# A change to a kernel

A Trainium2 kernel in Tile. Each change is traced through the code before it is run; then its result is given, and at the end why.

## The inputs

From the reference program:

~~~python
D_MODEL = 2048
BATCH = 1
SEQ = 256
DEPTH = 2
MEM_LEN = 256
EPS = 1e-6
ROPE_THETA = 10000.0
POOL_WINDOWS = (2, 4, 8, 16)
POOL_GROUPS = len(POOL_WINDOWS)
POOL_GC = D_MODEL // POOL_GROUPS
N_HEADS = 16
HEAD_DIM = D_MODEL // N_HEADS
IDX_HEADS = 16
IDX_DIM = 64
TOPK_MAX = 256
Q_BLOCK = 128
X_HEADS = 4
X_HEAD_DIM = 128
FFN_HIDDEN = ((8 * D_MODEL + 3 * 256 - 1) // (3 * 256)) * 256
ATTN_SPLITS = (N_HEADS * HEAD_DIM, HEAD_DIM, HEAD_DIM, IDX_HEADS * IDX_DIM, IDX_DIM, IDX_HEADS)
ATTN_IN = sum(ATTN_SPLITS)
N_POOL_LAYERS = (DEPTH + 1) // 2
N_ATTN_LAYERS = DEPTH // 2
HEAD_DIM_2 = 64
HALF_DIM = HEAD_DIM_2 // 2
N_MIXERS = 4
N_HEADS_PER_MIXER = 8
MIX_WIDTH = N_MIXERS * N_HEADS_PER_MIXER * HEAD_DIM_2
IN_COLS = 4 * MIX_WIDTH + N_HEADS_PER_MIXER
N_QK_NORMED = 3
RMS_EPS = 1e-6
DILATED_SEGMENTS = ((128, 1), (512, 4), (2048, 16))
MOBA_BLOCK = 256
MOBA_TOPK = 3
MOBA_Q_CHUNK = 64
NEG = -1e30
SCALE = HEAD_DIM_2 ** -0.5
_drawn_inputs = setup_inputs
def setup_inputs(seed=0):
    out = dict(first_inputs(seed))
    for name, value in second_inputs(seed + 1).items():
        if name != "x":
            out[name + "_2"] = value
    return out
def setup_inputs(seed=0):
    import zlib
    import numpy as np
    out = dict(_drawn_inputs(seed))
    spreads = {}
    factors = {'norm_xattn': 7.207,
     'norm_memory': 5.672,
     'norm_gain_2': 4.979,
     'q_norm_gain_2': 8.0,
     'k_norm_gain_2': 8.0}
    for name, (base, spread) in spreads.items():
        noise = np.random.default_rng([zlib.crc32(name.encode()), seed]).standard_normal(out[name].shape)
        drawn = base * np.exp(spread * noise) if base else spread * noise
        out[name] = jnp.asarray(drawn.astype(out[name].dtype))
    for name, factor in factors.items():
        out[name] = (out[name] * factor).astype(out[name].dtype)
    return out
~~~

## The kernel

This version passes the check below. Parts that the changes do not touch are left out, as marked.

~~~python
from contextlib import ExitStack
import numpy as np
import concourse.bacc as bacc
import concourse.bass as bass
import concourse.tile as tile
from concourse import mybir
from concourse.bass_utils import run_bass_kernel_spmd
F32 = mybir.dt.float32
F32R = mybir.dt.float32r
I32 = mybir.dt.int32
AF = mybir.ActivationFunctionType
OP = mybir.AluOpType
AX = mybir.AxisListType
S = 256
D = 2048
KC = 16
# ... lines 17 to 20 left out
RAW_BUFS, HL_BUFS = 4, 4
STAGES = ("pool", "x0", "f0", "dsa", "x1", "f1", "b0", "b1")
G_MIX, G_XA, G_FFN, G_MEM, G_FIN, G_2, G_PS = 0, 2, 4, 6, 7, 8, 10
C_ID, C_COLS, N_C1 = 0, 1, 2
C_CAUS, N_CD = 0, 3
# ... lines 26 to 28 left out
def _plan():
    p = []
    st = set(STAGES)
# ... lines 32 to 44 left out
    def ffn(i):
        h = 0
        for n in HB_PARTS:
            for j in range(h, h + n):
                p.append((("fg", i, j), 2048))
                p.append((("fu", i, j), 2048))
            for m in range(16):
                p.append((("fo", i, h, m), n * 128))
            h += n
    def dsa():
        p.append((("dki",), 1280))
        for j in range(8):
            p.append((("dqi", j), 2048))
        p.append((("dk",), 2048))
        p.append((("dv",), 2048))
        for j in range(16):
            p.append((("dq", j), 2048))
        for part in range(2):
            for j in range(8):
                p.append((("do", part, j), 2048))
    def blk(i):
        for j in range(16):
            p.append((("bg", i, j), 2048))
        p.append((("bf", i), 128))
        for m in (0, 2, 1, 3):
            for k in ("bq", "bk", "bv"):
                for j in range(4):
                    p.append(((k, i, m, j), 2048))
        for m in range(16):
            p.append((("bo", i, m), 12 * 128))
        for j in range(4):
            p.append((("bo2", i, j), 2048))
# ... lines 77 to 80 left out
    if "pool" in st:
        for g in range(4):
            p.append((("pw", g), 2048))
    if "x0" in st:
        xatt(0)
    if "f0" in st:
        ffn(0)
    if "dsa" in st:
        dsa()
    if "x1" in st:
        xatt(1)
    if "f1" in st:
        ffn(1)
    if "b0" in st:
        blk(0)
    if "b1" in st:
        blk(1)
    return p
class Net:
    def __init__(self, ctx, tc, A):
# ... lines 101 to 113 stand in the diff
            return A["w_" + k][key[1], key[2]]
        if k == "pw":
            return A["w_pw"][key[1]]
        if k == "fg":
            return A["w_fi"][key[1], key[2]]
        if k == "fu":
            return A["w_fi"][key[1], 44 + key[2]]
        if k == "fo":
            _, i, h, m = key
            n = dict(zip((0, 16, 32), HB_PARTS))[h]
            return A["w_fo"][i, m][:, h * 128:(h + n) * 128]
        if k in ("dki", "dk", "dv"):
            return A["w_" + k]
        if k in ("dqi", "dq"):
            return A["w_" + k][key[1]]
        if k == "do":
            return A["w_do"][key[1], key[2]]
        if k == "bg":
            return A["w_bg"][key[1], key[2]]
        if k == "bf":
            return A["w_bf"][key[1]]
        if k in ("bv", "bq", "bk"):
            return A["w_" + k][key[1], key[2], key[3]]
        if k == "bo":
            return A["w_bo"][key[1], key[2]]
        if k == "bo2":
            return A["w_bo2"][key[1], key[2]]
        raise KeyError(key)
    def _dma_to(self, n):
        while self.nd < min(n, len(self.plan)):
            key, o, f = self.plan[self.nd]
            t = self.wpool.tile([128, TF], F32, name="wraw", bufs=RAW_BUFS)
            self.nc.sync.dma_start(t[:, :f], self._wap(key)[:, o:o + f])
            self.raw[self.nd] = t
            self.nd += 1
# ... lines 149 to 170 stand in the diff
        return (*self.curt, o % tf)
    BUFS = {"t": 8, "fs2": 2, "P": 4, "PT": 3, "sq2": 4, "ny": 4, "rx": 4, "rot": 1, "QK": 3, "V2": 2}
    def tmp(self, tag="t", shape=(128, 256), dt=F32):
        pool = self.tpool if tag == "t" or shape[-1] <= 16 else self.ph
        return pool.tile(list(shape), dt, name=tag, tag=tag, bufs=self.BUFS.get(tag, 3))
    def hb(self, c, dt=F32R):
        return self.big.tile([128, 512], dt, name=f"hb{c}", tag=f"hb{c}", bufs=1)
    def ps(self, name):
        return self.psum.tile([128, 512], F32, name=name, tag=name, bufs={"mm": 3, "s": 2, "t": 2, "o": 1}[name])
# ... lines 180 to 185 stand in the diff
            except StopIteration:
                self.gens.remove(g)
        if self.feed is not None:
            self.feed()
    def drain(self):
        while self.gens:
            self.tick()
# ... lines 193 to 198 stand in the diff
            hi, lo, o = self.w(key, off + i * 128)
            nc.tensor.matmul(ps, hi[:, o:o + 128], x, start=(i == 0), stop=False, skip_group_check=True)
            nc.tensor.matmul(ps[:, 256:512], lo[:, o:o + 128], x[:, 0:256], start=False,
# ... lines 202 to 207 stand in the diff
        for i, x in enumerate(xs):
            hi, lo, o = self.w(key, off + i * 128)
            p = ps[:, 0:256]
            nc.tensor.matmul(p, hi[:, o:o + 128], x[:, 0:256], start=(first and i == 0), stop=False)
            nc.tensor.matmul(p, hi[:, o:o + 128], x[:, 256:512], start=False, stop=False)
# ... lines 213 to 218 stand in the diff
            nc.tensor.matmul(ps[0:n, :], hi[:, o:o + n], x, start=(i == 0), stop=False, skip_group_check=True)
            nc.tensor.matmul(ps[0:n, 256:512], lo[:, o:o + n], x[:, 0:256], start=False,
# ... lines 221 to 226 stand in the diff
            wh, wl = hi[:, o:o + n], lo[:, o:o + n]
            for b in range(2):
                xh, xl = x[:, b * 128:b * 128 + 128], x[:, 256 + b * 128:256 + b * 128 + 128]
# ... lines 230 to 235 stand in the diff
        else:
            self.evq.append(fn)
            try:
                next(self.stat)
            except StopIteration:
                self.stat = None
# ... lines 242 to 244 left out
    def summed(self, ps, n=128):
        nc = self.nc
        b = self.tmp()
        nc.scalar.activation(b[0:n], ps[0:n, 256:512], AF.Copy)
        t = self.tmp()
        nc.vector.tensor_add(t[0:n], ps[0:n, 0:256], b[0:n])
        return t[0:n]
    def scaled(self, ps, R, out, n=128):
        self.nc.gpsimd.tensor_tensor(out, self.summed(ps, n), R[0:n], op=OP.mult)
    def unit(self, key, xs, fn):
# ... lines 255 to 269 stand in the diff
        if fast:
            nc.scalar.activation(q, src, AF.Square)
        else:
            nc.gpsimd.tensor_tensor(q, src, src, op=OP.mult)
        if not first:
            nc.gpsimd.tensor_tensor(acc, acc, q, op=OP.add)
    def rsqrt(self, y, v, n):
        nc = self.nc
        h = self.tmp("rsh", (128, n))
        i = self.tmp("rsi", (128, n), I32)
        t = self.tmp("rst", (128, n))
        nc.vector.tensor_scalar(h, v, -0.5, None, op0=OP.mult)
        nc.vector.tensor_scalar(i, v.bitcast(I32), 1, None, op0=OP.arith_shift_right)
        nc.vector.tensor_scalar(y.bitcast(I32), i, -1.0, float(0x5F3759DF), op0=OP.mult, op1=OP.add)
        for _ in range(4):
            nc.vector.tensor_mul(t, y, y)
            nc.vector.tensor_mul(t, t, h)
            nc.vector.scalar_tensor_tensor(y, t, 1.5, y, op0=OP.add, op1=OP.mult)
# ... lines 288 to 293 left out
    def bcast(self, out, r):
# ... lines 295 to 299 left out
        nc.scalar.activation(out, p[:, 0:256], AF.Copy)
    def norm_gen(self, acc, Rn, Rb):
        p = self.rowsum(acc)
        v = self.tmp("rsv", (128, 2))
        self.nc.vector.tensor_scalar(v, p, 1.0 / D, EPS, op0=OP.mult, op1=OP.add)
        self.rsqrt(Rn, v, 2)
        yield
        self.bcast(Rb, Rn)
    def norm2_gen(self, acc, acc2, Rn, Rb, X1b):
# ... lines 309 to 313 left out
        nc.vector.tensor_scalar(v, p, 1.0 / D, EPS, op0=OP.mult, op1=OP.add)
        self.rsqrt(r1, v, 2)
        p = self.rowsum(acc2)
# ... lines 317 to 319 left out
        nc.vector.tensor_scalar(v, v, 1.0, EPS, op0=OP.mult, op1=OP.add)
        self.rsqrt(r2, v, 2)
        nc.vector.tensor_mul(Rn, r1, r2)
        yield
        self.bcast(Rb, Rn)
        self.bcast(X1b, r1)
    def gain(self, n, c):
        return self.gains[:, n * 16 + c:n * 16 + c + 1]
    def prep(self, nxt, m, fast=False):
        if nxt is None:
            return
        x = self.XT[:, m, :]
        if nxt == "out":
            if m % 4 == 3:
# ... lines 334 to 352 stand in the diff
            self.stat = self.norm2_gen(self.acc, self.acc2, self.Rn, self.Rb, self.X1b)
        else:
            self.stat = self.norm_gen(self.acc, self.Rn, self.Rb)
    def resid(self, ps, m, nxt):
        nc = self.nc
# ... lines 358 to 360 left out
        self.prep(nxt, m)
    def resid_m(self, ps, m, nxt):
        x = self.XT[:, m, :]
        self.nc.vector.tensor_add(x, ps[:, 0:256], x)
        self.prep(nxt, m, True)
    QB = ((0, 128), (128, 384))
    def scores(self, fill, mask=None, maskr=None):
        nc = self.nc
        s = self.ps("s")
        P = self.tmp("P", (128, 384))
        fill(s)
        src = s
        if mask is not None:
            nc.vector.tensor_add(P, s[:, 0:384], mask)
            src = P
        nm = self.tmp("nm", (128, 2))
        sums = self.tmp("sums", (128, 2))
        for b, (lo, hi) in enumerate(self.QB):
            nc.vector.tensor_reduce(nm[:, b:b + 1], src[:, lo:hi], axis=AX.X, op=OP.max, negate=True)
            nc.scalar.activation(P[:, lo:hi], src[:, lo:hi], AF.Exp, bias=nm[:, b:b + 1], scale=1.0,
                                 accum_out=sums[:, b:b + 1])
        return P, sums
    def normed(self, ps):
        nc = self.nc
        P, sums = ps
        rec = self.tmp("rec", (128, 2))
        nc.vector.reciprocal(rec, sums)
        for b, (lo, hi) in enumerate(self.QB):
            nc.vector.tensor_scalar(P[:, lo:hi], P[:, lo:hi], rec[:, b:b + 1], None, op0=OP.mult)
        return P
    def turned(self, P):
        nc = self.nc
        pt = self.ps("t")
        for c in (0, 128, 256):
            nc.tensor.transpose(pt[:, c:c + 128], P[:, c:c + 128], self.ident())
        PT = self.tmp("PT", (128, 384))
        nc.scalar.activation(PT, pt[:, 0:384], AF.Copy)
        return PT
    def weighted(self, outs, Vs, PTs):
        nc = self.nc
        for o, V, PT in zip(outs, Vs, PTs):
            nc.tensor.matmul(o, V(0), PT[:, 0:256], start=True, stop=False, skip_group_check=True)
        for o, V, PT in zip(outs, Vs, PTs):
            nc.tensor.matmul(o[:, 128:256], V(1), PT[:, 256:384], start=False, stop=True, skip_group_check=True)
    def pair_gen(self, fills, Vs, outs, done, mask=None):
        a = self.scores(fills[0], mask)
        yield
        P0 = self.normed(a)
        a = self.scores(fills[1], mask)
        yield
        T0 = self.turned(P0)
        P1 = self.normed(a)
        yield
        T1 = self.turned(P1)
        yield
        o = outs()
        self.weighted(o, Vs, (T0, T1))
        done(o)
    def mem_prep(self, mload):
# ... lines 420 to 433 stand in the diff
        nc = self.nc
        KT = self.kvp[i].tile([128, 4, 256], F32, name=f"KT{i}")
        self.KT[i] = KT
        def ev(ps, j):
            nc.vector.scalar_tensor_tensor(KT[:, j, :], self.summed(ps), 128.0 ** -0.5, self.Mb, op0=OP.mult,
                                           op1=OP.mult)
        for j in range(4):
            self.unit(("xk", i, j), self.M, lambda ps, j=j: ev(ps, j))
    def kv_v(self, i, stat=None):
# ... lines 443 to 446 left out
        for j in range(4):
            self.mm_n(pp, ("xv", i, j), self.M[4 * j:4 * j + 4], 512, j == 0, j == 3)
            if stat is not None and j >= 2:
                next(stat, None)
            self.tick()
        for b in range(2):
            nc.vector.tensor_scalar(VN[:, b, :], pp[b], self.Mn[:, b:b + 1], None, op0=OP.mult)
    def pool_gen(self, pm):
# ... lines 455 to 462 stand in the diff
        yield
        for g in range(4):
            win = 2 << g
            for hf in range(2):
                c0 = 4 * g + 2 * hf
                h = cur = pm.tile([128, 2, 272], F32, name="pc", tag="pc", bufs=4)
                nc.vector.memset(cur[:, :, 0:16], 0.0)
                nc.gpsimd.tensor_tensor(cur[:, :, 16:272], self.XT[:, c0:c0 + 2, :],
                                        self.Rb[:, None, :].to_broadcast([128, 2, 256]), op=OP.mult)
# ... lines 472 to 476 left out
                while sh < win:
                    nx = pm.tile([128, 2, 272], F32, name="pc", tag="pc", bufs=4)
                    if 2 * sh < win:
                        nc.vector.memset(nx[:, :, 0:16], 0.0)
                    nc.vector.tensor_add(nx[:, :, 16:272], cur[:, :, 16:272], cur[:, :, 16 - sh:272 - sh])
                    cur = nx
                    sh *= 2
                d = pm.tile([128, 2, 256], F32, name="pd", tag="pd", bufs=1)
                nc.vector.tensor_mul(d, cur[:, :, 16:272], cnt[:, g:g + 1, :].to_broadcast([128, 2, 256]))
# ... lines 486 to 492 stand in the diff
            for c in range(4):
                m = 4 * g + c
                ps = self.mm_m(("pw", g), c * 512, self.X[4 * g:4 * g + 4])
                x = self.XT[:, m, :]
                self.nc.vector.scalar_tensor_tensor(x, ps[:, 0:256], self.gain(G_PS, m), x, op0=OP.mult,
                                                    op1=OP.add)
            for c in range(4):
                self.prep(nxt, 4 * g + c, True)
# ... lines 501 to 506 stand in the diff
                             start=True, stop=True)
        nm = self.tmp("nm", (128, 2))
        nc.vector.tensor_reduce(nm, s.rearrange("p (b k) -> p b k", b=2), axis=AX.X, op=OP.max, negate=True)
        P = self.tmp("P", (128, 512))
        sums = self.tmp("sums", (128, 2))
        for b in range(2):
            nc.scalar.activation(P[:, b * 256:b * 256 + 256], s[:, b * 256:b * 256 + 256], AF.Exp,
                                 bias=nm[:, b:b + 1], scale=1.0, accum_out=sums[:, b:b + 1])
        rec = self.tmp("rec", (128, 2))
        nc.vector.reciprocal(rec, sums)
        for b in range(2):
            nc.vector.tensor_scalar(P[:, b * 256:b * 256 + 256], P[:, b * 256:b * 256 + 256],
                                    rec[:, b:b + 1], None, op0=OP.mult)
        yield
        pt = self.ps("t")
        for b in range(2):
            for k in range(2):
                nc.tensor.transpose(pt[:, k * 256 + b * 128:k * 256 + b * 128 + 128],
                                    P[:, b * 256 + k * 128:b * 256 + k * 128 + 128], self.ident())
        PT = self.tmp("PT", (128, 512))
        nc.scalar.activation(PT, pt, AF.Copy)
        yield
        o = self.ps("o")[:, 0:256]
# ... lines 530 to 538 stand in the diff
            self.kv_k(i)
        self.O = [None] * 4
        self.softmax_tables()
# ... lines 542 to 555 stand in the diff
        h0 = 0
        for n in HB_PARTS:
            H = [None] * n
            for j in range(n):
                st = {}
                def ev_g(ps, st=st):
                    g = self.tmp()
                    nc.gpsimd.tensor_tensor(g, self.summed(ps), self.Rb, op=OP.mult)
                    sg = self.tmp()
                    nc.scalar.activation(sg, g, AF.Silu)
                    s2 = self.tmp("fs2")
                    nc.gpsimd.tensor_tensor(s2, sg, self.Rb, op=OP.mult)
                    st["s"] = s2
                def ev_u(ps, st=st, j=j, H=H):
                    h = self.tmp()
                    nc.vector.tensor_mul(h, self.summed(ps), st["s"])
                    H[j] = self.hb(j)
                    self.split(H[j], h)
# ... lines 574 to 587 stand in the diff
        parts, rest = [], two_pi
        for _ in range(3):
            q = 2.0 ** (7 - np.floor(np.log2(rest)))
            parts.append(float(np.floor(rest * q) / q))
            rest -= parts[-1]
        parts.append(float(np.float32(rest)))
        magic = 1.5 * 2 ** 23
        pi_below = float(np.nextafter(np.float32(np.pi), np.float32(0)))
        for name, col in (("a", 0), ("i", 1)):
            inv = self.cst[:, C_COLS * 128 + 2 * col:C_COLS * 128 + 2 * col + 1]
            sgn = self.cst[:, C_COLS * 128 + 2 * col + 1:C_COLS * 128 + 2 * col + 2]
            ang = self.tmp()
            nc.vector.tensor_scalar(ang, pf, inv, None, op0=OP.mult)
            k = self.tmp()
            nc.vector.tensor_scalar(k, ang, float(1.0 / two_pi), magic, op0=OP.mult, op1=OP.add)
# ... lines 603 to 610 stand in the diff
            nc.vector.tensor_scalar(sn, sn, sgn, None, op0=OP.mult)
            b = self.tmp()
            nc.vector.tensor_scalar(b, ang, -1.0, None, op0=OP.mult)
            nc.vector.tensor_tensor(b, b, ang, op=OP.min)
# ... lines 615 to 620 stand in the diff
            nc.sync.dma_start(rot[a:a + half], x[a + half:a + 2 * half])
            nc.sync.dma_start(rot[a + half:a + 2 * half], x[a:a + half])
        yield
        c = x.shape[1]
        cb, sb = (t[0:n, None, :].to_broadcast([n, c, 256]) for t in (cs, sn))
        nc.gpsimd.tensor_tensor(x, x, cb, op=OP.mult)
        nc.vector.tensor_tensor(rot, rot, sb, op=OP.mult)
        yield
        nc.vector.tensor_add(x, x, rot)
        if then:
            then()
    def dsa(self, nxt):
# ... lines 633 to 641 stand in the diff
        QI = dp.tile([128, 8, 256], F32, name="QI")
        WI = dp.tile([128, 2, 16], F32, name="WI")
        VT = dp.tile([128, 256], F32, name="VT")
        VA = dp.tile([128, 2, 128], F32, name="VA")
        MASK = dp.tile([128, 384], F32R, name="MASK")
        QA, O = [None] * 16, [None] * 16
        st = {"qi": 0}
        ready = []
        ps = self.mm_few(("dki",), 80)
        def ev_ki(ps):
            self.scaled(ps, self.Rb, KW[:, 0, :], 80)
# ... lines 653 to 655 left out
            def gen():
# ... lines 657 to 661 left out
                yield
                yield from self.rope_gen(KW[0:64, 0:1, :], KW[0:64, 1:2, :], 32, *self.ropes["i"], then, 64)
            self.gens.append(gen())
        self.after(lambda: ev_ki(ps))
        self.tick()
        def ev_qi(ps, j):
            self.scaled(ps, self.Rb, QI[:, j, :])
            if j % 4 == 3:
# ... lines 670 to 672 left out
                self.gens.append(self.rope_gen(QI[:, j - 3:j + 1, :], rot, 32, *self.ropes["i"], then))
        for j in range(8):
            self.unit(("dqi", j), self.X, lambda ps, j=j: ev_qi(ps, j))
            if j == 5:
                self.gens.append(self.index_gen(st, QI, KI, WI, MASK, cd))
        def ev_k(ps):
            self.scaled(ps, self.Rb, KA[:, 0, :])
            def then():
                nc.vector.tensor_scalar(KA[:, 0, :], KA[:, 0, :], 128.0 ** -0.5, None, op0=OP.mult)
            self.gens.append(self.rope_gen(KA[:, 0:1, :], KA[:, 1:2, :], 64, *self.ropes["a"], then))
        self.unit(("dk",), self.X, ev_k)
        def ev_v(ps):
            self.scaled(ps, self.Rb, VT)
            def gen():
# ... lines 687 to 689 left out
                nc.scalar.activation(VA.rearrange("p b d -> p (b d)"), p[:, 0:256], AF.Copy)
                return
                yield
            self.gens.append(gen())
        self.unit(("dv",), self.X, ev_v)
        def heads_gen(h):
# ... lines 696 to 707 left out
            yield
            P = [self.normed(x) for x in a]
            yield
            T = [self.turned(x) for x in P]
            yield
# ... lines 713 to 715 left out
            for r in range(2):
                O[h + r] = self.hb(h + r)
                self.split(O[h + r], o[:, r * 256:r * 256 + 256])
        def feed():
            if st.get("mask") and ready and st["next"] + 1 in ready:
                self.gens.append(heads_gen(st["next"]))
# ... lines 722 to 724 left out
        def ev_q(ps, j):
            self.scaled(ps, self.Rb, QA[j][:, 0, :])
            self.gens.append(self.rope_gen(QA[j][:, 0:1, :], QA[j][:, 1:2, :], 64, *self.ropes["a"],
                                           lambda: ready.append(j)))
        for j in range(16):
            QA[j] = self.big.tile([128, 2, 256], F32, name=f"qa{j}", tag=f"hb{j}", bufs=1)
            self.unit(("dq", j), self.X, lambda ps, j=j: ev_q(ps, j))
            if j == 0:
                self.softmax_tables()
        while O[7] is None:
            self.tick()
        for part in range(2):
            if part:
# ... lines 738 to 743 stand in the diff
                    self.resid(ps, 2 * t + c, nxt if part else None)
                self.tick()
    def index_gen(self, st, QI, KI, WI, MASK, cd):
        nc = self.nc
        acc = self.ph.tile([128, 384], F32, name="iacc")
        nc.vector.tensor_copy(acc, cd)
        h = 0
        while h < 16:
            if st["qi"] * 8 <= h:
                yield
                continue
            rels = []
            for r in range(2):
# ... lines 757 to 761 left out
                rel = self.tmp("P", (128, 384))
                nc.scalar.activation(rel, s[:, 0:384], AF.Relu)
                rels.append(rel)
            yield
            for r in range(2):
                for b, (lo, hi) in enumerate(self.QB):
                    nc.vector.scalar_tensor_tensor(acc[:, lo:hi], rels[r][:, lo:hi], WI[:, b, h + r:h + r + 1],
                                                   acc[:, lo:hi], op0=OP.mult, op1=OP.add)
            h += 2
        for r in range(8):
            for b, (lo, hi) in enumerate(self.QB):
                m8 = self.tmp("m8", (128, 8))
                nc.vector.max(m8, acc[:, lo:hi])
                nc.vector.match_replace(acc[:, lo:hi], m8, acc[:, lo:hi], -3e38)
            if r % 3 == 2:
                yield
        nc.vector.tensor_scalar(acc, acc, -2e38, NEG, op0=OP.is_gt, op1=OP.mult)
        nc.vector.tensor_add(MASK, acc, cd)
        st["mask"] = True
    def hn_gen(self, x, gain, put):
# ... lines 782 to 784 left out
        yield
# ... lines 786 to 788 left out
        nc.scalar.activation(y, p, AF.Ln, scale=1.0 / 64, bias=self.eps)
        nc.scalar.activation(y, y, AF.Exp, scale=-0.5)
# ... lines 791 to 802 left out
        ps = self.mm_few(("bf", i), 8)
# ... lines 804 to 808 left out
        nc.scalar.activation(l, l, AF.Exp, scale=-1.0)
# ... lines 810 to 816 left out
    def block2(self, i, nxt):
        nc = self.nc
        bp = self.ph
        first = self.fin
# ... lines 821 to 872 left out
        for m in (0, 2, 1, 3):
# ... lines 874 to 879 left out
            def forget_rows(qk, T=T):
                t = T[qk] = bp.tile([128, 8, 256], F32, name=("QF", "KF")[qk], tag="QK", bufs=3)
                cum_b = self.cum[64:72, None, :].to_broadcast([8, 8, 256])
                lo, hi = ((64, 96), (96, 64))[qk]
# ... lines 884 to 889 left out
            def pairs_ready(m=m, T=T, V=V):
                for j in range(4):
                    pairs.append(lambda j=j: pair(m, j, T[0], T[1], V))
            def ev(ps, qk, j, m=m, T=T, left=left, roped=roped, V=V):
                if m == 1:
                    if qk == 0:
                        nc.vector.scalar_tensor_tensor(T[0][:, j, :], self.summed(ps), 0.125, self.Rb,
                                                       op0=OP.mult, op1=OP.mult)
                    else:
                        self.scaled(ps, self.Rb, T[1][:, j, :])
                    return
                x = rx[:, j, :] if m == 3 else T[qk][:, j, :]
                self.scaled(ps, self.Rb, x)
# ... lines 903 to 907 left out
                def put(gain, y):
                    if m == 3:
                        for r in range(2):
                            sl = slice(64 * r, 64 * r + 64)
                            nc.vector.scalar_tensor_tensor(T[qk][0:64, 2 * j + r, :], x[sl], gain[sl], y[sl],
                                                           op0=OP.mult, op1=OP.mult)
                    else:
                        nc.vector.scalar_tensor_tensor(x, x, gain, y, op0=OP.mult, op1=OP.mult)
                        left[qk] -= 1
                        if left[qk] == 0:
                            rot = self.tmp("rot", (128, 4, 256))
                            self.gens.append(self.rope_gen(T[qk], rot, 32, self.c2(C_COS, 2), self.c2(C_SIN, 2),
                                                           roped_one))
                self.gens.append(self.hn_gen(x, self.hg[:, g:g + 1], put))
            for qk in range(2):
                if m == 3:
                    forget_rows(qk)
                for j in range(4):
                    self.unit(("bq" if qk == 0 else "bk", i, m, j), self.X, lambda ps, qk=qk, j=j: ev(ps, qk, j))
            pp = [self.ps("mm"), self.ps("mm")]
            for j in range(4):
                self.mm_n(pp, ("bv", i, m, j), self.X[4 * j:4 * j + 4], 512, j == 0, j == 3)
                self.tick()
            nc.vector.tensor_scalar(V[:, 0, :], pp[0], self.Rn[:, 0:1], None, op0=OP.mult)
            nc.scalar.activation(V[:, 1, :], pp[1], AF.Copy, scale=self.Rn[:, 1:2])
            if m in (1, 3):
# ... lines 934 to 945 stand in the diff
        nc = self.nc
        zs, ls = [], []
        def score(r):
            q, k = qks[r]
            z = self.ps("st"[r])
# ... lines 951 to 956 left out
            a = self.tmp("P", (128, 384))
            nc.scalar.activation(a, z[:, 0:384], AF.Abs)
            nc.scalar.activation(a, a, AF.Exp, scale=-1.0)
            nc.scalar.activation(a, a, AF.Ln, bias=1.0)
            zs.append(z)
            ls.append(a)
        def logs(r):
            nc.vector.scalar_tensor_tensor(ls[r], zs[r][:, 0:384], 0.0, ls[r], op0=OP.max, op1=OP.add)
        def weights(r):
# ... lines 966 to 972 left out
            PT = self.tmp("PT", (128, 384))
            nc.scalar.activation(PT, z[:, 0:384], AF.Exp)
            return PT
        score(0)
        yield
        logs(0)
        score(1)
        yield
        T0 = weights(0)
        logs(1)
        yield
        T1 = weights(1)
        yield
# ... lines 986 to 988 left out
    def run(self):
        nc, tc, ctx, A = self.nc, self.tc, self.ctx, self.A
        st = STAGES
        ctx.enter_context(tc.manual_schedule())
        cp = ctx.enter_context(tc.tile_pool(name="const", bufs=1))
        self.stats = ctx.enter_context(tc.tile_pool(name="stats", bufs=1))
        self.tpool = ctx.enter_context(tc.tile_pool(name="tmp", bufs=2))
        self.psum = ctx.enter_context(tc.tile_pool(name="ps", bufs=1, space=bass.MemoryType.PSUM))
        self.wpool = ctx.enter_context(tc.tile_pool(name="w", bufs=1))
        self.big = big = ctx.enter_context(tc.tile_pool(name="big", bufs=1))
        self.XT = big.tile([128, KC, S], F32, name="XT")
        XOP = big.tile([128, KC, 512], F32R, name="XOP")
        self.X = [XOP[:, c, :] for c in range(KC)]
# ... lines 1002 to 1006 left out
        self.gfin2 = cp.tile([128, 16], F32, name="gfin2")
# ... lines 1008 to 1010 left out
        self.acc2 = cp.tile([128, 256], F32, name="acc2")
        nc.sync.dma_start(self.gains, A["gains"])
# ... lines 1013 to 1015 left out
        first = {"pool": "stat", "x0": G_XA, "f0": G_FFN, "dsa": G_MIX + 1, "x1": G_XA + 1, "f1": G_FFN + 1,
                 "b0": "fin", "b1": G_2 + 1}
        def begin():
            nc.sync.dma_start(self.cst, A["consts"])
            nc.sync.dma_start(self.hg, A["hgain"])
            nc.sync.dma_start(self.fbias, A["fbias"])
            nc.scalar.activation(self.identr, self.ident(), AF.Copy)
            nc.vector.tensor_scalar(self.hg[:, 0::2], self.hg[:, 0::2], 0.125, None, op0=OP.mult)
            nc.vector.tensor_mul(self.gfin2, self.gains[:, G_FIN * 16:G_FIN * 16 + 16],
# ... lines 1025 to 1032 stand in the diff
        def phase(name):
            return tc.tile_pool(name=name, bufs=1)
        with phase("b1") as self.b1:
            self.KT, self.VN = {}, {}
            with ExitStack() as c0:
                self.kvp = [c0.enter_context(phase("kv0")), self.b1]
                if "x0" in st or "x1" in st:
                    with phase("mload") as mload:
                        self.mem_prep(mload)
                begin()
                with phase("poolmix") as pm:
                    if "pool" in st:
                        self.gens.append(self.pool_gen(pm))
                    if "x0" in st:
                        self.kv_v(0, self.norm_gen(self.macc, self.Mn, self.Mb))
                        self.kv_k(0)
                        self.kv_k(1)
                    elif "x1" in st:
                        for _ in self.norm_gen(self.macc, self.Mn, self.Mb):
                            pass
                    self.drain()
                    if "pool" in st:
                        self.pool_mix(nxt("pool"))
# ... lines 1056 to 1067 stand in the diff
            if "f1" in st:
                with phase("ff1") as self.ph:
                    self.ffn(1, nxt("f1"))
        if "b0" in st or "b1" in st:
            with phase("b2") as self.ph:
                self.cst2 = self.ph.tile([128, N_C2 * 128], F32, name="cst2")
                nc.sync.dma_start(self.cst2, A["consts2"])
                self.stickr = self.ph.tile([128, 128], F32R, name="stickr")
                self.diagr = self.ph.tile([128, 128], F32R, name="diagr")
                m = self.tmp()
                nc.sync.dma_start(m, A["masks"])
                nc.scalar.activation(self.stickr, m[:, 0:128], AF.Copy)
                nc.scalar.activation(self.diagr, m[:, 128:256], AF.Copy)
                self.fin = "b0" in st
                if "b0" in st:
                    self.block2(0, nxt("b0"))
                if "b1" in st:
                    self.block2(1, nxt("b1"))
def _consts():
# ... lines 1087 to 1099 left out
    mult = ((dist >= 0) & (dist <= 128)) * 1 + ((dist >= 0) & (dist % 4 == 0)) + ((dist >= 0) & (dist % 16 == 0))
# ... lines 1101 to 1103 left out
    return {
        "consts": blocks(N_C1, a=(C_ID, np.eye(128)), b=(C_COLS, cols)),
        "constd": blocks(N_CD, a=(C_CAUS, caus), b=(C_CAUS + 2, caus)),
        "consts2": blocks(
# ... lines 1108 to 1110 left out
            g=(C_COS, np.cos(ang)), h=(C_SIN, np.sin(ang) * sgn[:, None])),
# ... lines 1112 to 1115 left out
def _cols(w, lo=0, hi=None):
# ... lines 1117 to 1170 left out
def _build(arrays):
    nc = bacc.Bacc("TRN2", target_bir_lowering=False, num_devices=1)
    A = {n: nc.dram_tensor(f"in_{n}_dram", v.shape, mybir.dt.from_np(v.dtype), kind="ExternalInput").ap()
         for n, v in arrays.items()}
    A["out"] = nc.dram_tensor("out_0_dram", (128, KC, S), F32, kind="ExternalOutput").ap()
# ... lines 1176 to 1186 left out
~~~

## The check

Each version is built for the chip and then run in the instruction-level simulator with its race detector on. The run must end, and the outputs must be finite and agree with the reference within bounds. A version can fail by a data race, a semaphore race, a deadlock, NaN or inf, wrong values, a read of memory that it has not written, or a refusal by the build. The simulator fills memory that was never written with NaN and refuses most reads of bytes that still belong to an earlier tile. Tile gives a tile its slot at its first write; tiles of one tag take their slots in the order in which the code first writes them, while other ready work may be reordered; a deadlock over slots is found when the kernel is built.

## Change 1, to the kernel above

~~~diff
--- before.py
+++ after.py
@@ -101,13 +101,14 @@
         self.tc, self.nc, self.A = tc, tc.nc, A
         self.ctx = ctx
         self.plan = [(key, o, min(_tf(key), f - o)) for key, f in _plan() for o in range(0, f, _tf(key))]
-        self.nd = self.ns = self.nx = 0
+        self.nd = self.ns = self.nl = self.nx = 0
         self.raw, self.hl = {}, {}
         self.cur = None
         self.gens = []
         self.evq = []
         self.stat = None
         self.feed = None
+        self.late, self.soon = [], []
     def _wap(self, key):
         k, A = key[0], self.A
         if k in ("xk", "xv", "xq", "xo"):
@@ -149,22 +150,29 @@
     def _split_to(self, n):
         while self.ns < min(n, len(self.plan)):
             self._dma_to(self.ns + 1)
-            key, o, f = self.plan[self.ns]
+            f = self.plan[self.ns][2]
             t = self.raw.pop(self.ns)
             hi = self.wpool.tile([128, TF], F32R, name="whi", bufs=HL_BUFS)
+            self.nc.scalar.activation(hi[:, :f], t[:, :f], AF.Copy)
+            self.hl[self.ns] = (hi, t, f)
+            self.ns += 1
+    def _lo_to(self, n):
+        while self.nl < min(n, len(self.plan)):
+            self._split_to(self.nl + 1)
+            hi, t, f = self.hl[self.nl]
             lo = self.wpool.tile([128, TF], F32R, name="wlo", bufs=HL_BUFS)
-            self.nc.scalar.activation(hi[:, :f], t[:, :f], AF.Copy)
             self.nc.vector.tensor_sub(lo[:, :f], t[:, :f], hi[:, :f].bitcast(F32))
-            self.hl[self.ns] = (hi, lo)
-            self.ns += 1
+            self.hl[self.nl] = (hi, lo)
+            self.nl += 1
     def w(self, key, o):
         tf = _tf(key)
         want = (key, o // tf * tf)
         if self.cur != want:
             i = self.nx
             assert self.plan[i][:2] == want, (self.plan[i], want)
+            self._lo_to(i + HL_BUFS - 1)
             self._split_to(i + HL_BUFS)
-            self._dma_to(i + HL_BUFS + RAW_BUFS)
+            self._dma_to(i + HL_BUFS - 1 + RAW_BUFS)
             self.nx += 1
             self.cur = want
             self.curt = self.hl.pop(i)
@@ -180,6 +188,8 @@
     def ident(self, a=0, b=128):
         return self.cst[a:b, a:b]
     def tick(self):
+        while self.soon:
+            self.soon.pop(0)()
         for g in list(self.gens):
             try:
                 next(g)
@@ -193,6 +203,7 @@
     def softmax_tables(self):
         self.nc.scalar.preload_act_table_set("natural_log_exp_and_others")
     def mm_t(self, key, off, xs):
+        self.flush(1)
         nc, ps = self.nc, self.ps("mm")
         n = len(xs)
         for i, x in enumerate(xs):
@@ -202,6 +213,7 @@
                              stop=(i == n - 1), skip_group_check=True)
         return ps
     def mm_m(self, key, off, xs, ps=None, first=True, last=True):
+        self.flush(1)
         nc = self.nc
         ps = ps or self.ps("mm")
         n = len(xs)
@@ -213,6 +225,7 @@
             nc.tensor.matmul(p, lo[:, o:o + 128], x[:, 0:256], start=False, stop=(last and i == n - 1))
         return ps
     def mm_few(self, key, n):
+        self.flush(1)
         nc, ps = self.nc, self.ps("mm")
         for i, x in enumerate(self.X):
             hi, lo, o = self.w(key, i * n)
@@ -221,6 +234,7 @@
                              stop=(i == KC - 1), skip_group_check=True)
         return ps
     def mm_n(self, pp, key, xs, n, first=True, last=True):
+        self.flush(1)
         nc = self.nc
         for i, x in enumerate(xs):
             hi, lo, o = self.w(key, i * n)
@@ -230,6 +244,11 @@
                 nc.tensor.matmul(pp[b], xh, wh, start=(first and i == 0), stop=False)
                 nc.tensor.matmul(pp[b], xh, wl, start=False, stop=False)
                 nc.tensor.matmul(pp[b], xl, wh, start=False, stop=(last and i == len(xs) - 1))
+    def flush(self, keep=0):
+        while self.soon:
+            self.soon.pop(0)()
+        while len(self.late) > keep:
+            self.late.pop(0)()
     def after(self, fn):
         if self.stat is None:
             fn()
@@ -255,15 +274,17 @@
         ps = self.mm_t(key, 0, xs)
         self.after(lambda: fn(ps))
         self.tick()
-    def split(self, out, src, scale=None):
-        nc = self.nc
+    def split(self, out, src, scale=None, late=False):
+        nc = self.nc
+        hi, lo = out[:, 0:256], out[:, 256:512]
         if scale is None:
-            nc.scalar.activation(out[:, 0:256], src, AF.Copy)
-            nc.vector.tensor_sub(out[:, 256:512], src, out[:, 0:256].bitcast(F32))
+            nc.scalar.activation(hi, src, AF.Copy)
+            fn = lambda: nc.vector.tensor_sub(lo, src, hi.bitcast(F32))
         else:
-            nc.scalar.activation(out[:, 0:256], src, AF.Copy, scale=scale)
-            nc.vector.scalar_tensor_tensor(out[:, 256:512], src, scale, out[:, 0:256].bitcast(F32),
-                                           op0=OP.mult, op1=OP.subtract)
+            nc.scalar.activation(hi, src, AF.Copy, scale=scale)
+            fn = lambda: nc.vector.scalar_tensor_tensor(lo, src, scale, hi.bitcast(F32), op0=OP.mult,
+                                                        op1=OP.subtract)
+        (self.late if late else self.soon).append(fn)
     def sq_acc(self, acc, src, first, fast=False):
         nc = self.nc
         q = acc if first else self.tmp()
@@ -334,19 +355,21 @@
                 self.nc.sync.dma_start(self.A["out"][:, m - 3:m + 1, :], self.XT[:, m - 3:m + 1, :])
             return
         if nxt == "fin":
-            g = self.tmp()
-            self.nc.gpsimd.tensor_scalar(g, x, self.gain(G_FIN, m), None, op0=OP.mult)
-            self.split(self.X[m], x, self.gfin2[:, m:m + 1])
+            self.split(self.X[m], x, self.gfin2[:, m:m + 1], True)
             self.sq_acc(self.acc, x, m == 0)
-            self.sq_acc(self.acc2, g, m == 0)
+            q = self.tmp() if m else self.acc2
+            self.nc.scalar.activation(q, x, AF.Square, scale=self.gain(G_FIN, m))
+            if m:
+                self.nc.gpsimd.tensor_tensor(self.acc2, self.acc2, q, op=OP.add)
             return
         if nxt != "stat":
-            self.split(self.X[m], x, self.gain(nxt, m))
+            self.split(self.X[m], x, self.gain(nxt, m), True)
         self.sq_acc(self.acc, x, m == 0, fast and m % 2 == 1 or nxt == "stat")
     def new_norm(self):
         self.Rn = self.stats.tile([128, 2], F32, name="Rn", tag="Rn", bufs=2)
         self.Rb = self.stats.tile([128, 256], F32, name="Rb", tag="Rb", bufs=2)
     def start_norm(self, kind=None):
+        self.flush()
         self.new_norm()
         if kind == "fin":
             self.X1b = self.stats.tile([128, 256], F32, name="X1b", tag="X1b", bufs=1)
@@ -420,14 +443,21 @@
         nc = self.nc
         self.M = [self.hb(m) for m in range(16)]
         self.macc = self.b1.tile([128, 256], F32, name="macc")
+        ts = []
         for q in range(4):
             t = mload.tile([128, 4, 256], F32, name="mraw", tag="mraw", bufs=4)
             nc.sync.dma_start(t, self.A["memT"][:, q * 4:q * 4 + 4, :])
+            ts.append(t)
             self._dma_to(q + 1)
+        for q in range(4):
             for c in range(4):
                 m = q * 4 + c
-                self.split(self.M[m], t[:, c, :], self.gain(G_MEM, m))
-                self.sq_acc(self.macc, t[:, c, :], m == 0)
+                self.split(self.M[m], ts[q][:, c, :], self.gain(G_MEM, m), True)
+                self.sq_acc(self.macc, ts[q][:, c, :], m == 0)
+                self.flush(1)
+            self._split_to(q + 1)
+            self._lo_to(q + 1)
+        self.flush()
         self.Mn = self.b1.tile([128, 2], F32, name="Mn")
         self.Mb = self.b1.tile([128, 256], F32, name="Mb")
     def kv_k(self, i):
@@ -455,8 +485,12 @@
         nc = self.nc
         cnt = pm.tile([128, 4, 256], F32, name="cnt")
         nc.sync.dma_start(cnt, self.A["cnt"])
-        for _ in range(4):
-            yield
+        yield
+        for m in range(KC):
+            self.prep("stat", m)
+            if m % 8 == 7:
+                yield
+        yield
         self.new_norm()
         for _ in self.norm_gen(self.acc, self.Rn, self.Rb):
             yield
@@ -486,7 +520,9 @@
                 nc.vector.tensor_sub(d, d, hk[:, :, 16:272])
                 for c in range(2):
                     self.split(self.X[c0 + c], d[:, c, :], self.gain(G_MIX, c0 + c))
-                yield
+                self.flush()
+                if g > 1 or hf:
+                    yield
     def pool_mix(self, nxt):
         for g in range(4):
             pss = []
@@ -501,6 +537,8 @@
     def xatt_gen(self, i, h, Q):
         nc = self.nc
         KT, VN = self.KT[i], self.VN[i]
+        if h < 3 or i == 0:
+            yield
         s = self.ps("s")
         for b in range(2):
             nc.tensor.matmul(s[:, b * 256:b * 256 + 256], Q[:, b * 128:b * 128 + 128], KT[:, h, :],
@@ -530,9 +568,11 @@
         for k in range(2):
             nc.tensor.matmul(o, VN[:, k, h * 128:h * 128 + 128], PT[:, k * 256:k * 256 + 256],
                              start=(k == 0), stop=(k == 1))
-        self.O[h] = self.hb(h) if i else self.oxp.tile([128, 512], F32R, name=f"ox{h}")
-        self.split(self.O[h], o)
+        O = self.O
+        O[h] = self.hb(h) if i else self.oxp.tile([128, 512], F32R, name=f"ox{h}")
+        self.split(O[h], o)
     def xattn(self, i, nxt):
+        nc = self.nc
         self.start_norm()
         if i not in self.KT:
             self.kv_v(i)
@@ -542,14 +582,25 @@
         for h in range(4):
             Q = self.tmp("rx")
             def ev(ps, Q=Q, h=h):
-                self.scaled(ps, self.Rb, Q)
+                nc.vector.tensor_mul(Q, self.summed(ps), self.Rb)
                 self.gens.append(self.xatt_gen(i, h, Q))
             self.unit(("xq", i, h), self.X, ev)
         if i == 0:
             self.kv_v(1)
-        self.drain()
+            self.drain()
+        pss = {}
+        while self.gens:
+            if self.O[2] is not None and not pss:
+                self.flush()
+                pss = {m: self.mm_m(("xo", i, 0), m * 512, self.O[0:3], last=False) for m in range(2)}
+            self.tick()
+        self.flush()
         for m in range(16):
-            self.resid_m(self.mm_m(("xo", i, m // 4), m % 4 * 512, self.O), m, nxt)
+            if m in pss:
+                ps = self.mm_m(("xo", i, 0), m * 512 + 384, self.O[3:4], pss[m], first=False)
+            else:
+                ps = self.mm_m(("xo", i, m // 4), m % 4 * 512, self.O)
+            self.resid_m(ps, m, nxt)
     def ffn(self, i, nxt):
         nc = self.nc
         self.start_norm()
@@ -574,14 +625,18 @@
                 self.unit(("fg", i, h0 + j), self.X, ev_g)
                 self.unit(("fu", i, h0 + j), self.X, ev_u)
             last = h0 + n == 44
+            self.flush()
             for m in range(16):
                 self.unit(("fo", i, h0, m), H, lambda ps, m=m: self.resid(ps, m, nxt if last else None))
             h0 += n
-    def rope_tables(self):
-        nc = self.nc
-        pi = self.tmp("P", (128, 256), I32)
+    def rope_gen0(self):
+        nc = self.nc
+        self.cd = self.rt.tile([128, N_CD * 128], F32, name="cd")
+        nc.sync.dma_start(self.cd, self.A["constd"])
+        pi = self.rt.tile([128, 256], I32, name="pi")
         nc.sync.dma_start(pi, self.A["positions"].to_broadcast([128, 256]))
-        pf = self.tmp("PT")
+        pf = self.rt.tile([128, 256], F32, name="pf")
+        yield
         nc.vector.tensor_copy(pf, pi)
         self.ropes = {}
         two_pi = 2.0 * np.pi
@@ -603,8 +658,8 @@
             nc.vector.tensor_scalar(k, k, -magic, None, op0=OP.add)
             for part in parts:
                 nc.vector.scalar_tensor_tensor(ang, k, -part, ang, op0=OP.mult, op1=OP.add)
-            sn = self.ph.tile([128, 256], F32, name="sin" + name)
-            cs = self.ph.tile([128, 256], F32, name="cos" + name)
+            sn = self.rt.tile([128, 256], F32, name="sin" + name)
+            cs = self.rt.tile([128, 256], F32, name="cos" + name)
             a = self.tmp()
             nc.vector.tensor_scalar(a, ang, pi_below, -pi_below, op0=OP.min, op1=OP.max)
             nc.scalar.activation(sn, a, AF.Sin)
@@ -615,6 +670,7 @@
             nc.vector.tensor_scalar(b, b, float(np.pi / 2), None, op0=OP.add)
             nc.scalar.activation(cs, b, AF.Sin)
             self.ropes[name] = (cs, sn)
+            yield
     def rope_gen(self, x, rot, half, cs, sn, then=None, n=128):
         nc = self.nc
         for a in range(0, n, 2 * half):
@@ -633,9 +689,7 @@
         nc = self.nc
         self.start_norm()
         dp = self.ph
-        cd = dp.tile([128, N_CD * 128], F32, name="cd")
-        nc.sync.dma_start(cd, self.A["constd"])
-        self.rope_tables()
+        cd = self.cd
         KW = dp.tile([80, 2, 256], F32, name="KW")
         KI = dp.tile([128, 256], F32, name="KI")
         KA = dp.tile([128, 2, 256], F32, name="KA")
@@ -738,6 +792,7 @@
                 while O[15] is None:
                     self.tick()
                 self.feed = None
+            self.flush()
             for t in range(8):
                 for c in range(2):
                     ps = self.mm_t(("do", part, t), c * 1024, O[8 * part:8 * part + 8])
@@ -934,12 +989,14 @@
                 pairs_ready()
         while any(y is None for y in Y[0:12]):
             self.tick()
+        self.flush()
         for m in range(16):
             self.resid(self.mm_t(("bo", i, m), 0, Y[0:12]), m, None)
             self.tick()
         while pairs or self.gens:
             self.tick()
         self.feed = None
+        self.flush()
         for m in range(16):
             self.resid_m(self.mm_m(("bo2", i, m // 4), m % 4 * 512, Y[12:16]), m, nxt)
     def stick_gen(self, qks, Vs, outs, done):
@@ -1025,8 +1082,10 @@
                                  self.gains[:, G_2 * 16:G_2 * 16 + 16])
             for q in range(4):
                 nc.sync.dma_start(self.XT[:, 4 * q:4 * q + 4, :], A["xT"][:, 4 * q:4 * q + 4, :])
-            for m in range(KC):
-                self.prep(first[st[0]], m)
+            if st[0] != "pool":
+                for m in range(KC):
+                    self.prep(first[st[0]], m)
+                self.flush()
         def nxt(s):
             k = st.index(s) + 1
             return first[st[k]] if k < len(st) else "out"
@@ -1056,12 +1115,16 @@
                 if "x0" in st:
                     with phase("ox") as self.oxp, phase("xa0") as self.ph:
                         self.xattn(0, nxt("x0"))
-            if "f0" in st:
-                with phase("ff0") as self.ph:
-                    self.ffn(0, nxt("f0"))
-            if "dsa" in st:
-                with phase("dsa") as self.ph:
-                    self.dsa(nxt("dsa"))
+            with phase("rt") as self.rt:
+                if "dsa" in st:
+                    self.gens.append(self.rope_gen0())
+                if "f0" in st:
+                    with phase("ff0") as self.ph:
+                        self.ffn(0, nxt("f0"))
+                self.drain()
+                if "dsa" in st:
+                    with phase("dsa") as self.ph:
+                        self.dsa(nxt("dsa"))
             if "x1" in st:
                 with phase("xa1") as self.ph:
                     self.xattn(1, nxt("x1"))
~~~

### Trace

1. Hunks in order.
 - Init: `nl`, `late`, `soon` added.
 - `_split_to`/`_lo_to`/`w`: whi, wlo and wraw (4 slots each) get separate hi and lo counters, and the prefetch becomes i+7.
 - `tick`, `flush`, `mm_*`: deferred lo subtractions are issued here.
 - `split`: hi is written at once, lo is queued.
 - `prep`: late splits; `acc2` comes from an ACT Square with a gain scale.
 - `start_norm`: full flush.
 - `mem_prep`: two loops, with early weight splits.
 - `pool_gen`: does the statistics and flushes per half group.
 - `xatt_gen`/`xattn`: an extra yield, DVE Q scaling, partial `xo` sums in `pss`.
 - `ffn`, `dsa`, `block2`: flushes.
 - `rope_gen0`: tables in pool `rt`, built during f0.
 - `run`: `prep` skipped for pool; `rt` phase.

2. Weight pipeline. `mem_prep` calls `_split_to(q + 1)` and `_lo_to(q + 1)`, so ns = nl = 4 after q=3, with raw 0..3 loaded by `_dma_to(q + 1)`. At i=0: `_lo_to(3)` and `_split_to(4)` do nothing, and `_dma_to(7)` writes raw 4..6 into slots whose lo is issued. At i=1: `_lo_to(4)`, then `_split_to(5)` writes whi 4 over whi 0, whose matmuls are already issued. `_dma_to(8)` reuses the slot of raw 3, whose lo is issued. At a middle i, raw i+6 takes the slot of raw i+2, and `_lo_to(i+3)` covers index i+2. At the end `min(n, len(self.plan))` stops each loop. `hl.pop(i)` sees a pair because nl ≥ i+1, so no triple reaches `curt`. This closes.

3. Is any lo half read before it is written? Late splits write X. X is next read after `start_norm`, which runs `self.flush()`. `flush(1)` may leave one late entry, but inside a stage it belongs to the next stage's operand. In `pool_mix`, group g's matmuls are issued before `prep` overwrites X[4g..], so the order is write after read. M is closed by the `self.flush()` at the end of `mem_prep`. Pool's X halves are flushed before the yield. H, O and Y are read only by `mm_*`, whose `flush(1)` empties `soon` entirely. The late sources are XT slices, which are not rewritten before the flush, or the four `mraw` tiles with four slots.

4. Do deferred reads outlive their source slots? In `ev_u`, `h` is one of 8 "t" slots and `unit` ticks straight after, which pops `soon` before any generator runs. When the statistic ends and two queued evictions run together, ev_g takes b, t, g, sg and ev_u takes b, t, h, which is 7 of 8. Pool's `d` has one slot, and `self.flush()` precedes the next `d`.

5. The hardest place is `self.split(O[h], o)`, where `o` is the single-slot PSUM tag "o". `norm_gen` has one yield, so the second `xq` unit ends it; the lines that then run `evq` are left out. If both evictions run there, generators 0 and 1 move together. In one tick generator 0 writes o, copies hi and queues its subtraction. Generator 1 then writes its own o tile, which needs generator 0's subtraction, popped only at the next tick or flush.

6. Does that close into a cycle? For i=1 that tick has generators 2 and 3 in the transpose step, which uses PE and ACT only, so no DVE work sits before the queued subtraction. For i=0 generator 3 is at its scores: PE writes `s` after generator 1's matmul, and DVE's `tensor_reduce(nm, ...)` is written in code before the queued subtraction. With both engines held to code order, PE would wait for the subtraction, the subtraction would stand behind the reduce, and the reduce would wait for PE. The subtraction itself needs only generator 0's o and hi, both finished, so it is ready. Under the stated rule, ready work may pass work that is not, and only first writes of one tag keep order; that breaks the cycle. `tc.manual_schedule()` could narrow this, and its effect is not printed, so a residual deadlock risk remains.

7. PSUM safety of the late read: Tile's release of a tile depends on all its accessors, the deferred one included, so generator 1's matmul cannot overwrite generator 0's o. The Trainium skill's PSUM page warns that two engines in one bank and quadrant collide even when both read; ACT's copy and the DVE subtraction are already ordered because the subtraction reads hi.

8. The `pss` path. For i=1, h=3 skips the first yield, so generators 2 and 3 end in the same tick. `while self.gens` then finds an empty list, and `pss` stays empty. Had it run, m=0 and m=1 would take two of three "mm" slots, with `start` on the first part only and `stop` on the second. The column order 0..383, then 384..511 covers the same products.

9. `fin`: `AF.Square` with `scale=self.gain(G_FIN, m)` gives (x·g)², the former value. The ScalarE page states that scale may be a [128,1] operand. At m=0 ACT writes `acc2` itself; later terms are added on gpsimd from SBUF, which is legal.

10. Statistics for pool move into the generator: `begin()` issues the XT loads before it is appended, m=0 initialises `acc`, and all 16 run before `norm_gen`. `pool_mix` restarts `acc` after that read.

11. `rope_gen0`: `cd`, `pi`, `pf` and the sin/cos tiles live in `rt`, which encloses both ff0 and dsa. `self.drain()` completes `self.ropes` before `dsa` reads it. Its "t" scratch is used within one step. `rt` adds 1536+1024+1024+4096 = 7680 bytes in ff0, and about 2 KiB net in dsa; growth is small.

12. Weighing. No unwritten lo half, wrong index or illegal operand was found. The riskiest access is the deferred read of the one-slot "o" tile in cross-attention 0; release on all accessors, together with the subtraction being ready on its own, closes it. The forecast is a pass, with a slot deadlock as the main alternative.

Verdict before the run: it passes the check (chance of passing: 60 in 100).

### Result

The version deadlocked.

~~~text
DeadlockException: Deadlock detected!
Tile o_1723 (needed by I-1724, InstMatmult from kernel.py::569) is waiting for a slot of tag 'o' (without tag= or offset=, a tile's tag is its name) of pool 'ps' (bufs=1); all of that tag's slots are held by o_1718.
Tile wraw_1754 (needed by I-1755, InstDMACopy from kernel.py::147) is waiting for a slot of tag 'wraw' (without tag= or offset=, a tile's tag is its name) of pool 'w' (bufs=4); all of that tag's slots are held by wraw_1607, wraw_1629, wraw_1686, wraw_1704.
If the tiles on a line above must be live at the same time, raise bufs= for their tag or give some of them another tag.
  line 1246, in kernel: nc = _build(arrays)
  line 1239, in _build: with ExitStack() as outer:
~~~

## Trying a fix

Steps 5 and 6 found this fault: o_1718 holds the single 'o' slot that the matmul I-1724 awaits, and its queued subtraction is issued too late. The wraw line is probably backlog. Draining `soon` inside `ps` before any "o" request also covers left-out callers.

~~~diff
--- before.py
+++ after.py
@@ -185,4 +185,6 @@
         return self.big.tile([128, 512], dt, name=f"hb{c}", tag=f"hb{c}", bufs=1)
     def ps(self, name):
+        while name == "o" and self.soon:
+            self.soon.pop(0)()
         return self.psum.tile([128, 512], F32, name=name, tag=name, bufs={"mm": 3, "s": 2, "t": 2, "o": 1}[name])
     def ident(self, a=0, b=128):
~~~

Each queued subtraction now stands in code before the matmul that needs its "o" slot, and before the `tensor_reduce` of generator 3. It needs only the earlier tile and its hi copy, so it can finish and release the slot. No tile or byte is added, and late splits stay queued. What remains is a second fault hidden by this one, such as a wrong order in left-out lines. Chance of passing: 77 in 100.

The patched version passed the check.

The run confirms that the patched version gets past the slot deadlock and passes; it was not run on a chip. It does not show which left-out lines ask for "o". The patch cures the fault. It gives up only the delay of subtractions still queued when "o" is requested. Draining `soon` in `xatt_gen`, before `o = self.ps("o")[:, 0:256]`, would be narrower. The forecast's "Each queued subtraction" before the `tensor_reduce` is too wide: generator 1's own stays queued past it.

## Why change 1 failed

The release of a PSUM tile waits for all its accessors, as step 7 says, and a tag with one slot turns that into a wait of the next first write. The Tile rules in the check say that other ready work may be reordered, but `tc.manual_schedule()` holds each engine to code order here. The message names the held slot and the waiting matmul; the rest of the ring is read from the code. Before the change, `split` issued its `tensor_sub` immediately, so the old tile's last reader stood in code ahead of the next head's request.

On a chip. The build stops while the instructions are being ordered, so no program exists and nothing reaches a chip.

The trace in hindsight. Step 6 wrote out the ring, then dismissed it because ready work "may pass work that is not". That freedom was relied on in spite of `ctx.enter_context(tc.manual_schedule())`, which the step itself said could narrow it, and it was kept only as a residual risk. The printed order, the second `o` matmul first and the first tile's last reader after it, with `"o": 1`, was warning enough.

Step 7 took the release on all accessors as protection. It does prevent an overwrite, but it is also the waiting edge of the deadlock, and step 12 wrongly used it to close the risk. The patched version keeps that edge and moves the reader ahead of it.

To carry over. When a change defers the last read of a tile whose tag has one slot, look for paths on which the code's next first write of the tag comes before that read, including two generators stepped in one tick. Issue the read first there, or show that nothing which must run ahead of it waits for that first write. Do not count on reordering to break a ring under a manual schedule.
